# A change to a kernel

A Trainium2 kernel in Tile. Each change is traced through the code before it is run; then its result is given, and at the end why.

## The inputs

From the reference program:

~~~python
D_MODEL = 2048
BATCH = 1
SEQ = 512
DEPTH = 1
DEC_BATCH = 8
DEC_SEQ = 1
PAST_LEN = 2048
PAGE_SIZE = 128
N_META = 16
HEAD_DIM = 64
N_Q_HEADS = 16
N_KV_HEADS = 4
Q_PER_KV = N_Q_HEADS // N_KV_HEADS
ATTN_WIDTH = N_Q_HEADS * HEAD_DIM
KV_WIDTH = N_KV_HEADS * HEAD_DIM
WINDOW = 128
BLOCK = 128
ROPE_THETA = 10000.0
SSM_WIDTH = D_MODEL // 2
SSM_GROUP = 16
N_SSM_GROUPS = SSM_WIDTH // SSM_GROUP
SSM_STATE = 64
EPS = 1e-6
Q_END = ATTN_WIDTH
K_END = Q_END + KV_WIDTH
V_END = K_END + KV_WIDTH
ZA_END = V_END + ATTN_WIDTH
U_END = ZA_END + SSM_WIDTH
ZS_END = U_END + SSM_WIDTH
GA_END = ZS_END + D_MODEL
IN_WIDTH = GA_END + D_MODEL
IN_SPLITS = (Q_END, K_END, V_END, ZA_END, U_END, ZS_END, GA_END)
kernel_name = "hybrid_swa_sink_s5_meta_decode_step"
~~~

The reference program's inputs, by name, type and shape:

~~~text
x_prompt: float32 [1, 512, 2048]
x_sample: float32 [8, 1, 2048]
cache_win_k: float32 [1, 8, 128, 4, 64]
cache_win_v: float32 [1, 8, 128, 4, 64]
cache_meta_k: float32 [1, 8, 16, 4, 64]
cache_meta_v: float32 [1, 8, 16, 4, 64]
state_ssm_re: float32 [1, 8, 64, 64]
state_ssm_im: float32 [1, 8, 64, 64]
meta_tokens: float32 [16, 2048]
norm_gain: float32 [1, 2048]
w_in: float32 [1, 2048, 8704]
q_norm_gain: float32 [1, 64]
k_norm_gain: float32 [1, 64]
sinks: float32 [1, 16]
a_re: float32 [1, 64, 64]
a_im: float32 [1, 64, 64]
log_dt: float32 [1, 64]
b_re: float32 [1, 64, 64, 16]
b_im: float32 [1, 64, 64, 16]
c_re: float32 [1, 64, 16, 64]
c_im: float32 [1, 64, 16, 64]
d_skip: float32 [1, 1024]
w_glu: float32 [1, 1024, 1024]
b_glu: float32 [1, 1024]
w_attn_out: float32 [1, 1024, 2048]
w_ssm_out: float32 [1, 1024, 2048]
w_out: float32 [1, 2048, 2048]
~~~

## The kernel

This version passes the check below. Parts that the changes do not touch are left out, as marked.

~~~python
import math
from contextlib import ExitStack
import numpy as np
import concourse.bass as bass
import concourse.tile as tile
from concourse import mybir
F32 = mybir.dt.float32
F32R = mybir.dt.float32r
I32 = mybir.dt.int32
AF = mybir.ActivationFunctionType
ALU = mybir.AluOpType
AX = mybir.AxisListType
P = 128
L = 66
NB = 2
NC = 132
CH = 268
def bc(ap, axis, n):
    a = ap.unsqueeze(axis)
    s = list(a.shape)
    s[axis] = n
    return a.to_broadcast(s)
class Mostly:
    def __init__(self, a, b):
        self.a, self.b = a, b
    def __getattr__(self, name):
        return getattr(self.a if name in ("tensor_tensor", "tensor_scalar", "tensor_copy", "memset") else self.b, name)
def acc_exp(v, pool, out, x, n):
    c = pool.tile([P, n], F32, name="ex_c")
    k = pool.tile([P, n], F32, name="ex_k")
    r = pool.tile([P, n], F32, name="ex_r")
    q = pool.tile([P, n], F32, name="ex_q")
    ki = pool.tile([P, n], I32, name="ex_i")
# ... lines 34 to 46 left out
def cmul(v, pool, out, a, br, bi, sh, tag):
    n = int(np.prod(sh))
    pat = {1: "p (r a) -> p r a", 2: "p (r a b) -> p r a b"}[len(sh)]
    kw = dict(zip("ab", sh))
    t1 = pool.tile([P, 2 * n], F32, name=tag + "1").rearrange(pat, r=2, **kw)
    t2 = pool.tile([P, 2 * n], F32, name=tag + "2").rearrange(pat, r=2, **kw)
    v.tensor_tensor(out=t1, in0=a, in1=bc(br, 1, 2), op=ALU.mult)
    v.tensor_tensor(out=t2, in0=a, in1=bc(bi, 1, 2), op=ALU.mult)
    v.tensor_tensor(out=out[:, 0], in0=t1[:, 0], in1=t2[:, 1], op=ALU.subtract)
    v.tensor_tensor(out=out[:, 1], in0=t1[:, 1], in1=t2[:, 0], op=ALU.add)
KEPT = (("prm", (3, 32)), ("lam", (2, 32)), ("lamp", (2, 4, 32)), ("Fk", (8, 32)), ("nF", (2, 32)), ("r4", (32,)),
        ("T6", (2, 32, 6)), ("T11", (2, 32, 11)), ("car", (2, 32)))
NKEPT = sum(int(np.prod(s)) for _, s in KEPT)
def shaped(ap, sh):
    n = "abc"[:len(sh)]
    return ap if len(sh) == 1 else ap.rearrange(f"p ({' '.join(n)}) -> p {' '.join(n)}", **dict(zip(n, sh)))
class Places:
    def __init__(self, flats, spots):
        self.free, self.spots, self.at = [[f, 0] for f in flats], dict(spots), {}
    def take(self, n):
        for f in self.free:
            if f[1] + n <= f[0].shape[1]:
                f[1] += n
                return f[0][:, f[1] - n:f[1]]
        raise ValueError("no place")
    def tile(self, shape, dt, name=None):
        n = int(np.prod(shape[1:]))
        if name not in self.at:
            spot = self.spots.get(name)
            if spot:
                base, o = spot
                if base not in self.at:
                    self.at[base] = self.take(self.spots[base, "size"])
                self.at[name] = self.at[base][:, o:]
            else:
                self.at[name] = self.take(n)
        t = self.at[name][:, 0:n]
        return shaped(t if dt == F32 else t.bitcast(dt), shape[1:])
# ... lines 85 to 98 left out
def kept(ap):
    r, o = {}, 0
    for nm, sh in KEPT:
        n = int(np.prod(sh))
        r[nm] = shaped(ap[:, o:o + n], sh)
        o += n
    r["Fre"], r["nFre"], r["nFim"] = r["Fk"][:, 0], r["nF"][:, 0], r["nF"][:, 1]
    return r
def ssm_prep(nc, K, tmp, psum, dram, R, ident, a_prm, later):
# ... lines 108 to 110 left out
    are, aim, ldt = prm[:, 0], prm[:, 1], prm[:, 2]
    dt = tmp.tile([P, 32], F32, name="dt")
    acc_exp(v, tmp, dt, ldt, 32)
    yield 3.0
    x = tmp.tile([P, 32], F32, name="xr")
    v.tensor_tensor(out=x, in0=are, in1=dt, op=ALU.mult)
    rho = tmp.tile([P, 32], F32, name="rho")
    acc_exp(v, tmp, rho, x, 32)
    th = tmp.tile([P, 32], F32, name="th")
# ... lines 120 to 122 left out
    n = tmp.tile([P, 2, 32], F32, name="sc_n")
    k = tmp.tile([P, 2, 32], F32, name="sc_k")
    r = tmp.tile([P, 2, 32], F32, name="sc_r")
    s = tmp.tile([P, 2, 32], F32, name="sc_s")
    q = tmp.tile([P, 2, 32], F32, name="sc_q")
# ... lines 128 to 149 left out
    e1 = tmp.tile([P, 2, 32], F32, name="e1")
# ... lines 151 to 154 left out
    g = tmp.tile([P, 2, 32], F32, name="f_g")
    m2 = tmp.tile([P, 32], F32, name="f_m")
    t = tmp.tile([P, 32], F32, name="f_t")
# ... lines 158 to 163 left out
    naim = tmp.tile([P, 32], F32, name="f_n")
    v.tensor_scalar(out=naim, in0=aim, scalar1=-1.0, scalar2=None, op0=ALU.mult)
    Fq = tmp.tile([P, 2, 32], F32, name="f_q")
# ... lines 167 to 180 left out
    ft = psum.tile([P, 512], F32, name="tr")
    fts = tmp.tile([P, 2, P], F32, name="fts")
# ... lines 183 to 189 left out
    FD = dram.tile([8, 32, P], F32, name="FD")
# ... lines 191 to 197 left out
    def norm(z, sh, tag):
        nn = int(np.prod(sh))
        a = tmp.tile([P, 2 * nn], F32, name=tag + "a").rearrange("p (r a) -> p r a", r=2)
        zz = z.rearrange("p r a b -> p r (a b)") if len(sh) == 2 else z
        v.tensor_tensor(out=a, in0=zz, in1=zz, op=ALU.mult)
        v.tensor_tensor(out=a[:, 0], in0=a[:, 0], in1=a[:, 1], op=ALU.add)
        v.tensor_scalar(out=a[:, 0], in0=a[:, 0], scalar1=-0.5, scalar2=1.5, op0=ALU.mult, op1=ALU.add)
        v.tensor_tensor(out=zz, in0=zz, in1=bc(a[:, 0], 1, 2), op=ALU.mult)
    def powers(tab, z, cnt, tag):
# ... lines 207 to 209 left out
        for i in range(3):
            nz = tmp.tile([P, 2, 32], F32, name=f"{tag}z{i}")
# ... lines 212 to 226 left out
    for n in ("z2", "z4"):
        nz = tmp.tile([P, 2, 32], F32, name=n)
# ... lines 229 to 231 left out
    Z = tmp.tile([P, 2, 32], F32, name="Z")
    cmul(v, tmp, Z, zs[2], zs[1][:, 0], zs[1][:, 1], (32,), "c32_")
    Zs = yield from powers(T11, Z, 11, "zb")
    c = tmp.tile([P, 2, 32], F32, name="zc")
    c2 = tmp.tile([P, 2, 32], F32, name="zc2")
# ... lines 237 to 242 left out
def ssm_states(nc, cst, pool, R, a_h0):
    v = nc.vector
    A0, N0 = (cst.tile([P, 32, 2, 8], F32, name=n) for n in ("A0", "N0"))
    nc.sync.dma_start(out=A0, in_=a_h0)
    R["A0"], R["N0"] = A0, N0
    R["sst"] = cst.tile([P, 32, 2, 8], F32, name="sst")
    R["pst"] = cst.tile([P, 32, 2], F32, name="pst")
# ... lines 250 to 253 left out
    t1, t2 = (pool.tile([P, 2, 512], F32, name=n, bufs=1)[:, 0].rearrange("p (a r s) -> p a r s", a=32, r=2) for n in ("rt1", "rt2"))
# ... lines 255 to 260 left out
def ssm_consts(nc, pool, dram, R, D, ub, a_bT, a_bN, a_cT, e32, d_skip, later, free):
    v = nc.vector
    ps = slice(4 * ub, 4 * ub + 4)
    f4 = pool.tile([P, 2, 512], F32, name="f4", bufs=1)
# ... lines 265 to 267 left out
    bN = pool.tile([P, 4, 2, 32], F32, name="bN", bufs=1)
    nc.sync.dma_start(out=bN, in_=a_bN[:, ps])
    c = pool.tile([P, 4, 2, 32], F32, name="c", bufs=1)
# ... lines 271 to 273 left out
    t1 = pool.tile([P, 4, 2, 4, 32], F32, name="ct1", bufs=1)
    t2 = pool.tile([P, 4, 2, 4, 32], F32, name="ct2", bufs=1)
    s1 = pool.tile([P, 4, 2, 32], F32, name="s1", bufs=1)
    s2 = pool.tile([P, 4, 2, 32], F32, name="s2", bufs=1)
    bb = pool.tile([P, 4, 2, 32], F32, name="bb", bufs=1)
    def times(dst, src, x):
        nc.scalar.activation(out=dst, in_=src, func=AF.Copy, scale=x)
# ... lines 281 to 296 left out
    B = pool.tile([P, 2, 512], F32, name="B")
    nc.sync.dma_start(out=B, in_=a_bT[ub])
    CL = pool.tile([P, 4, 2, 5, 32], F32, name="CL")
# ... lines 300 to 302 left out
    r1 = pool.tile([P, 2, 512], F32, name="rt1", bufs=1)
    r2 = pool.tile([P, 2, 512], F32, name="rt2", bufs=1)
# ... lines 305 to 326 left out
    k0 = pool.tile([P, P], F32, name="k0", bufs=1)
    nc.scalar.copy(out=k0[:, 32:P], in_=kp[:, 32:P])
    v.scalar_tensor_tensor(out=k0[:, 0:32], in0=e32, scalar=d_skip[:, ub:ub + 1], in1=kp[:, 0:32], op0=ALU.mult, op1=ALU.add)
    kD = dram.tile([P, P], F32, name="kD4", bufs=2)
# ... lines 331 to 334 left out
    tab = pool.tile([P, 2, 4, L], F32, name="tab")
    x = R["T11"][:, :, ps]
    y = R["T6"][:, :, ps]
    t1 = pool.tile([P, 4, 11, 6], F32, name="rt1", bufs=1)
    t2 = pool.tile([P, 4, 11, 6], F32, name="rt2", bufs=1)
    tv = tab.rearrange("p r a (i j) -> p r a i j", j=6)
    def outer(dst, i, j):
        v.tensor_tensor(out=dst, in0=bc(x[:, i], 3, 6), in1=bc(y[:, j], 2, 11), op=ALU.mult)
# ... lines 343 to 357 left out
def ssm_load(nc, U, uD):
    src = uD.rearrange("(a q) c -> q a c", a=4)
    for r in range(4):
        s, c = divmod(r, 2)
        rows, o = U[32 * r:32 * r + 32], c * CH
        nc.gpsimd.dma_start(out=rows[:, :, 12:8 + NC], in_=src[:, :, o + 8 + 128 * s:o + 136 + 128 * s])
        nc.gpsimd.dma_start(out=rows[:, :, 8:12], in_=src[:, :, o + 4 * s:o + 4 * s + 4])
    for rows, k in ((U[0:32], 0), (U[96:128], 8 + NC)):
        for c in range(2):
            nc.gpsimd.dma_start(out=rows[:, :, k + 4 * c:k + 4 * c + 4], in_=src[:, :, c * CH + 264:c * CH + CH])
def ssm_block(nc, pool, R, D, ub, y_out, later):
    v = nc.vector
    U, T = R["U"][ub % 2], R["T"][ub % 2]
    w = pool.tile([P, NB, 4, 2, L], F32, name="w", bufs=1)
    H = R["H"]
# ... lines 373 to 377 left out
    def place(h, i, e):
        if (h, i) == (1, 0):
            return bu[2][:, 140 * e:140 * e + 140]
        return bu[e][:, 280:420] if h else bu[i][:, 140 * e:140 * e + 140]
# ... lines 382 to 389 left out
    for h in range(2):
        p1 = pool.tile([P, 2, 2, NB, L], F32, name="p1", tag="rt1", bufs=1)
        p2 = pool.tile([P, 2, 2, NB, L], F32, name="p2", tag="rt2", bufs=1)
# ... lines 393 to 408 left out
    for n in range(NB):
        if n:
            g = w[:, n - 1, :, :, L - 1]
            k1 = pool.tile([P, 4, 2], F32, name="k1", bufs=1)
            k2 = pool.tile([P, 4, 2], F32, name="k2", bufs=1)
# ... lines 414 to 422 left out
    for n in range(NB):
        t1 = pool.tile([P, 4, 2, L], F32, name="rt1", bufs=1)
        t2 = pool.tile([P, 4, 2, L], F32, name="rt2", bufs=1)
# ... lines 426 to 445 left out
    ga = pool.tile([P, 4, 140], F32, name="g", bufs=1)
# ... lines 447 to 464 left out
NEG = -1.0e30
def rsqrt_dve(nc, pool, out, v_, shape, tag, end="t", iters=3):
    v = nc.vector
    t = pool.tile(shape, F32, name=tag + end)
    oi, vi = out.bitcast(I32), v_.bitcast(I32)
    v.tensor_scalar(out=oi, in0=vi, scalar1=1, scalar2=None, op0=ALU.arith_shift_right)
    v.tensor_scalar(out=oi, in0=oi, scalar1=-1.0, scalar2=1597463007.0, op0=ALU.mult, op1=ALU.add)
    for _ in range(iters):
        v.tensor_tensor(out=t, in0=v_, in1=out, op=ALU.mult)
        v.scalar_tensor_tensor(out=t, in0=t, scalar=-0.5, in1=out, op0=ALU.mult, op1=ALU.mult)
        v.scalar_tensor_tensor(out=out, in0=t, scalar=1.5, in1=out, op0=ALU.add, op1=ALU.mult)
def sample_heads(nc, pool, dram, smc, idn, raw, rk, rq, ps, later):
    v = nc.vector
    x, sw, rb = (pool.tile([P, 12, 8], F32, name=n, bufs=1) for n in ("x12", "s12", "r12"))
    qs, kvs = (pool.tile([P, n, 8], F32, name=nm, bufs=1) for nm, n in (("qs", 8), ("kvs", 4)))
# ... lines 480 to 508 left out
    qt = pool.tile([64, P], F32, name="qt", bufs=1)
    kt = pool.tile([32, P], F32, name="kt", bufs=1)
    nc.scalar.copy(out=qt, in_=ps[0:64, 0:128])
    nc.scalar.copy(out=kt, in_=ps[0:32, 128:256])
    qD = dram.tile([8, 8, P], F32, name="qD")
    kD = dram.tile([2, 8, 2, P], F32, name="kD")
# ... lines 515 to 520 left out
class Attn:
    def __init__(self, nc, pool, psum, dram, C, oT, gates, raw, rk, rq, later):
        self.nc, self.pool, self.psum, self.dram, self.C, self.oT = nc, pool, psum, dram, C, oT
        self.KH = [pool.tile([P, 4, 144], F32R, name=f"KH{i}", bufs=1) for i in range(4)]
        self.KL = [pool.tile([P, 4, 144], F32R, name=f"KL{i}", bufs=1) for i in range(4)]
        self.VV = pool.tile([P, 4, 256], F32, name="V", bufs=1)
        self.V = [self.VV[:, i] for i in range(4)]
        self.Vm = pool.tile([P, 256], F32, name="Vm", bufs=1)
        self.pm = pool.tile([P, 4, P], F32, name="pm", bufs=1)
        for t in (self.Vm, self.pm):
            nc.gpsimd.memset(t[64:128], 0.0)
        self.raw, self.rk, self.rq, self.gates = raw, rk, rq, gates
        self.QT, self.D = {}, {}
        self.held, self.later = None, later
    def load(self, i, W, row):
        nc, pool = self.nc, self.pool
        cs = slice(CH - W, CH)
        sb = pool.tile([P, 2, W], F32, name="sb")
        nc.sync.dma_start(out=sb, in_=self.raw[i][:, :, cs])
        sw = pool.tile([P, 2, W], F32, name="sw")
# ... lines 541 to 543 left out
        rb = pool.tile([P, 2 * W], F32, name="rb")
# ... lines 545 to 547 left out
    def load_q(self, kv):
        self.pre = [self.load(4 + n, 260, lambda h: self.rq[2 * n + h]) for n in (2 * kv, 2 * kv + 1)]
# ... lines 550 to 568 left out
    def keys(self, k_out):
# ... lines 570 to 572 left out
        for e in range(2):
            sb = yield from self.rope(rows[e], CH, self.C["kg"], self.C["kgs"])
            nc.sync.dma_start(out=k_out[e], in_=sb)
            for h in range(2):
                kv, own = 2 * e + h, slice(64 * h, 64 * h + 64)
                M = bc(sb[own, :, 0:8], 1, 4)
                def tm(t, part):
                    a = t[part]
                    b = a[:, :, 16:144].rearrange("p b (c s i) -> p c b s i", c=2, s=2)
                    return (b[:, 0], b[:, 1], a[:, :, 0:16].rearrange("p b (c i) -> p b c i", c=2))
                T = [sb[own, c, 8:264].rearrange("p (s b i) -> p b s i", s=2, b=4) for c in range(2)]
                KH, KL = self.KH[kv], self.KL[kv]
# ... lines 585 to 592 left out
    def values(self, e):
        nc, pool = self.nc, self.pool
        sb = pool.tile([P, 2, CH], F32, name="sv")
        nc.sync.dma_start(out=sb, in_=self.raw[2 + e])
        yield None
        vb = pool.tile([P, 4, P], F32, name="vb", tag=("po", "pp")[e], bufs=1)
# ... lines 599 to 601 left out
        mt = pool.tile([P, 4, 2, 8], F32, name="mt", bufs=1)
# ... lines 603 to 605 left out
        with self.later():
            ps, pm = (self.psum.tile([P, 512], F32, name=n) for n in ("tr", "wg"))
# ... lines 608 to 614 left out
    def queries(self, kv):
        nc, v = self.nc, self.nc.vector
        for j in range(2):
            sb = yield from self.rope(self.pre[j], 260, self.C["qg"], self.C["qgs"], True)
            for h in range(2):
                q = self.pool.tile([P, 4, P], F32R, name=f"QT{2 * j + h}", bufs=1)
# ... lines 621 to 627 left out
    def scores(self, kv, b):
        nc, pool, v, C = self.nc, self.pool, self.nc.vector, self.C
        KH = self.KH[kv].rearrange("p b k -> p (b k)")
        KL = self.KL[kv].rearrange("p b k -> p (b k)")
        k0 = 144 * (b - 1) + 16 if b else 0
        S = pool.tile([P, 4, 145], F32, name="S")
        nc.gpsimd.tensor_copy(out=S[:, :, 144], in_=C["sink"][:, 4 * kv:4 * kv + 4])
        for j in range(2):
            ps = self.psum.tile([P, 2, 512], F32, name="aux")
# ... lines 637 to 646 left out
    def softmax(self, kv, S):
        nc, pool, v, C = self.nc, self.pool, self.nc.vector, self.C
        m = pool.tile([P, 4], F32, name="m")
        v.tensor_reduce(out=m, in_=S, axis=AX.X, op=ALU.max)
        v.tensor_scalar(out=m, in0=m, scalar1=-0.125, scalar2=None, op0=ALU.mult)
        den = pool.tile([P, 4], F32, name="den")
# ... lines 653 to 656 left out
        Pn = pool.tile([P, 4, P], F32, name="Pn", bufs=1)
        Pm = pool.tile([P, 4, 16], F32, name="Pm", bufs=1)
# ... lines 659 to 662 left out
    def turn(self, kv, b, Pn, Pm):
        nc, pool, v, C = self.nc, self.pool, self.nc.vector, self.C
        ps, pv = (self.psum.tile([P, 512], F32, name=n) for n in ("tr", "wg"))
# ... lines 666 to 668 left out
        po = pool.tile([P, 4, P], F32, name="po", bufs=1)
# ... lines 670 to 674 left out
        if b:
            pp = pool.tile([P, 4, P], F32, name="pp", bufs=1)
# ... lines 677 to 679 left out
    def weigh(self, kv, b, pv, parts):
        nc = self.nc
        for i, (V, pr) in enumerate(parts):
            for e in range(2):
                nc.tensor.matmul(pv[64 * e:64 * e + 64, 0:256], lhsT=V, rhs=pr[:, e::2],
                                 start=(i == 0), stop=(i == len(parts) - 1))
        for x in range(2):
            o, g = (t[:, :, 0:256].rearrange("p c (s b i) -> p b c s i", s=2, b=4)[:, b]
                    for t in (self.oT[:, 2 * kv + x], self.zr[:, x]))
            nc.vector.tensor_tensor(out=o, in0=pv[:, 128 * x:128 * x + 128].rearrange("p (c s i) -> p c s i", c=2, s=2),
                                    in1=g, op=ALU.mult)
    def gate(self, kv):
        self.zr = self.pool.tile([P, 2, 2, 260], F32, name="zr", bufs=1)
        self.nc.sync.dma_start(out=self.zr.rearrange("p x c w -> p x (c w)"),
                               in_=self.gates[2 * kv:2 * kv + 2].rearrange("x p w -> p x w"))
    def blocks(self, kv, last):
        for b in range(4):
# ... lines 697 to 699 left out
            with self.later():
                S = self.scores(kv, b)
# ... lines 702 to 710 left out
            if b == 0:
                self.gate(kv)
                ks = slice(64 * kv, 64 * kv + 64)
                dv = self.pool.tile([P, 3, 64], F32, name="dV", bufs=1)
# ... lines 715 to 720 left out
            with self.later():
                parts = self.turn(*self.held, *self.P)
            yield 0.8
            yield None
            with self.later():
                self.weigh(*self.held, *parts)
    def sample(self, qD, kD, a_sink, a_kc, a_vc):
        nc, pool, v = self.nc, self.pool, self.nc.vector
        qv, vn = (pool.tile([P, 64], F32, name=n, bufs=1) for n in ("qv", "vn"))
        sk = pool.tile([P, 1], F32, name="sk", bufs=1)
        nc.gpsimd.dma_start(out=qv, in_=qD.rearrange("s b (e d) -> (s b e) d", e=2))
        nc.gpsimd.dma_start(out=sk, in_=a_sink)
        for r in range(4):
            nc.gpsimd.dma_start(out=vn[r::4], in_=kD[1].rearrange("s b (e d) -> (s b e) d", e=2))
        NK, CK = 144, 9
        s = pool.tile([P, NK], F32, name="ssc", bufs=1)
        new = kD[0].rearrange("s b (e d) -> (s b e) d", e=2)
        for c in range(16):
            t = pool.tile([P, CK, 64], F32, name="cache")
            n = CK if c < 15 else CK - 1
            nc.gpsimd.dma_start(out=t[:, 0:n], in_=a_kc[:, c * CK:c * CK + n])
            if n < CK:
                for r in range(4):
                    nc.gpsimd.dma_start(out=t[r::4, n], in_=new)
            v.tensor_tensor(out=t, in0=t, in1=bc(qv, 1, CK), op=ALU.mult)
            v.tensor_reduce(out=s[:, c * CK:(c + 1) * CK], in_=t, axis=AX.X, op=ALU.add)
            yield 1.5
        m = pool.tile([P, 4], F32, name="m")
        v.tensor_reduce(out=m[:, 0:1], in_=s, axis=AX.X, op=ALU.max)
        v.scalar_tensor_tensor(out=m[:, 0:1], in0=m[:, 0:1], scalar=0.125, in1=sk, op0=ALU.mult, op1=ALU.max)
        v.tensor_scalar(out=m[:, 1:2], in0=m[:, 0:1], scalar1=-1.0, scalar2=None, op0=ALU.mult)
        nc.scalar.activation(out=s, in_=s, func=AF.Exp, bias=m[:, 1:2], scale=0.125, accum_out=m[:, 2:3])
        nc.scalar.activation(out=m[:, 3:4], in_=sk, func=AF.Exp, bias=m[:, 1:2])
        v.tensor_tensor(out=m[:, 2:3], in0=m[:, 2:3], in1=m[:, 3:4], op=ALU.add)
        v.reciprocal(out=m[:, 2:3], in_=m[:, 2:3])
        v.tensor_scalar(out=s, in0=s, scalar1=m[:, 2:3], scalar2=None, op0=ALU.mult)
        o = pool.tile([P, 2, 64], F32, name="o_s", bufs=1)
        for c in range(16):
            t = pool.tile([P, 4, NK - 1], F32, name="cache")
            self.after = nc.gpsimd.dma_start(out=t, in_=a_vc[:, 4 * c:4 * c + 4]).ins
            v.tensor_tensor(out=t, in0=t, in1=bc(s[:, 0:NK - 1], 1, 4), op=ALU.mult)
            v.tensor_reduce(out=o[:, 0, 4 * c:4 * c + 4], in_=t, axis=AX.X, op=ALU.add)
            yield 1.5
        v.scalar_tensor_tensor(out=o[:, 0], in0=vn, scalar=s[:, NK - 1:NK], in1=o[:, 0], op0=ALU.mult, op1=ALU.add)
        v.tensor_copy(out=o[:, 1], in_=o[:, 0])
        yield None
        zs = pool.tile([P, 8, 2, 4], F32, name="zs", tag="qv", bufs=1)
        for c in range(2):
            nc.gpsimd.dma_start(out=zs[:, :, c], in_=self.gates[:, :, 260 * c + 256:260 * c + 260].rearrange("b p w -> p b w"))
        ps = self.psum.tile([P, 2, 512], F32, name="aux")
        with self.later():
            nc.tensor.transpose(out=ps[:, 0, 0:128], in_=o.rearrange("p a d -> p (a d)"), identity=self.C["idn"])
        for e in range(2):
            part = slice(64 * e, 64 * e + 64)
            src = ps[part, 0, 0:128].rearrange("p (c j b e) -> p e b c j", c=2, j=4, e=2)[:, e]
            for c in range(2):
                v.scalar_tensor_tensor(out=self.oT[part, :, c, 256:260], in0=src[:, :, c], scalar=4.0, in1=zs[part, :, c],
                                       op0=ALU.mult, op1=ALU.mult)
        yield 0.0
NUNIT = 176
BUDGET = 5.8
GBUDGET = 0.4
BUDGET2, BUDGET3, BUDGET4 = 5.2, 2.8, 4.2
HIGH = 4000
ATTC = (("kg", 1), ("kgs", 1), ("qg", 1), ("qgs", 1), ("mown", P), ("mprev", P), ("bd64", 4), ("sink", 16))
NXR = 10
NWARM = 9
NA, NQ = 4, 13
XORDER = list(range(16, 24)) + list(range(16)) + list(range(32, 40)) + list(range(24, 32)) + list(range(40, 48))
ORDER1 = [(k, 0) for k in "xuhuhuhhuhhuhhuhhuhhu"]
for _k in "hu":
    for _n, _i in enumerate([i for i, o in enumerate(ORDER1) if o[0] == _k]):
        ORDER1[_i] = (_k, _n)
class Background:
    def __init__(self, tc, lanes=3):
        self.tc, self.after = tc, ()
        self.lanes = [[] for _ in range(lanes)]
        self.credit, self.fair, self.cap = 0.0, True, 3.0
    def add(self, gen, lane=0):
        self.lanes[lane].append(gen)
    def step(self, budget):
        self.credit = min(self.credit, self.cap) + budget
        ways = list(self.lanes)
        while any(ways) and self.credit > 0:
            for q in ways if self.fair else ways[:1]:
                if not q or self.credit <= 0:
                    continue
                try:
                    with ExitStack() as st:
                        for ins in self.after:
                            st.enter_context(self.tc.issue_after(ins))
                        cost = next(q[0])
                except StopIteration:
                    q.pop(0)
                    continue
                if cost is None:
                    ways = [w for w in ways if w is not q]
                    break
                self.credit -= cost
            ways = [w for w in ways if w]
    def drain(self):
        while any(self.lanes):
            self.step(1e6)
        self.credit = 0.0
class Stream:
    def __init__(self, tc, nc, pool, w, ahead=2):
        self.tc, self.nc, self.pool, self.w, self.ahead = tc, nc, pool, w, ahead
        self.made, self.i, self.parts, self.limit = 0, 0, {}, NUNIT
    def tiles(self, i, pool=None):
        raw = (pool or self.pool).tile([P, 8, P], F32, name="raw", bufs=3)
        hi = (pool or self.pool).tile([P, 8, P], F32R, name="whi", bufs=3)
        lo = (pool or self.pool).tile([P, 8, P], F32R, name="wlo", bufs=3)
        self.parts[i] = (hi, lo)
        return raw, hi, lo
    def piece(self, i, t, ks):
        nc = self.nc
        raw, hi, lo = (a[:, ks] for a in t)
        nc.sync.dma_start(out=raw, in_=self.w[i][:, ks])
        nc.scalar.copy(out=hi, in_=raw)
        self.dve = nc.vector.tensor_tensor(out=lo, in0=raw, in1=hi.bitcast(F32), op=ALU.subtract).ins
    def make(self, i):
        with self.tc.high_priority(offset=HIGH):
            self.piece(i, self.tiles(i), slice(0, 8))
    def fill(self, n):
        while self.made < min(self.limit, self.i + n):
            self.make(self.made)
            self.made += 1
    def get(self, ahead=None):
        self.fill(1 + (self.ahead if ahead is None else ahead))
        self.i += 1
        return self.parts.pop(self.i - 1)
class Quads:
    LOADS = (0, 1, 2, None, 3, None, None)
    SUMS = ((), (), ((1, 2),), ((1, 0), (2, 0)), ((1, 3),), (), ())
    SRC = (0, 1, 1, 1, 1, 3, 2)
    def __init__(self, tc, nc, w, first, n, pool, more_raw, more_parts):
        self.tc, self.nc, self.w, self.first, self.n, self.pool = tc, nc, w, first, n, pool
        self.more, self.fourth, self.mr, self.mp = None, None, more_raw, more_parts
        self.loaded, self.made, self.i = 0, 0, 0
        self.raw, self.parts = {}, {}
    def load(self, upto):
        while self.loaded < min(upto, 4 * self.n):
# ... lines 863 to 868 left out
            t = pool.tile([P, 8, P], F32, name="raw", bufs=bufs)
# ... lines 870 to 873 left out
    def make(self, r):
# ... lines 875 to 881 left out
        pool, bufs = (self.pool, 3) if r % (3 + self.mp) < 3 else (self.more, self.mp)
        hi = pool.tile([P, 8, P], F32R, name="whi", bufs=bufs)
        lo = pool.tile([P, 8, P], F32R, name="wlo", bufs=bufs)
        with self.tc.high_priority(offset=HIGH):
# ... lines 886 to 891 left out
    def upto(self, n):
        while self.made < min(7 * self.n, n):
            self.make(self.made)
            self.made += 1
    def get(self, ahead=3):
        self.upto(self.i + 1 + ahead)
        self.i += 1
        return self.parts.pop(self.i - 1)
def trunk(tc, A, O):
    nc = tc.nc
    v = nc.vector
    PS, DR = bass.MemoryType.PSUM, bass.MemoryType.DRAM
    st = ExitStack()
    ent = st.enter_context
    cst = ent(tc.tile_pool(name="cst", bufs=1))
    wp = ent(tc.tile_pool(name="wp", bufs=2))
    ev = ent(tc.tile_pool(name="ev", bufs=2))
    dram = ent(tc.tile_pool(name="dram", bufs=1, space=DR))
    auxc, mmc = (tc.tile_pool(name=n, bufs=b, space=PS) for n, b in (("auxp", 1), ("mmp", 2)))
    aux, mmp = auxc.__enter__(), mmc.__enter__()
    bg = Background(tc)
    bud = [BUDGET]
    ws = Stream(tc, nc, wp, A["w"])
    def const(name, pool=cst, dt=F32, bufs=None):
        t = pool.tile(list(A[name].shape), dt, name="k_" + name, bufs=bufs)
        nc.sync.dma_start(out=t, in_=A[name])
        return t
    R_ = cst.tile([P, 2, CH], F32, name="R")
    at = att = oT = orp = None
    gD = dram.tile([48, P, 520], F32, name="gD")
    yD = dram.tile([8, P, 520], F32, name="yD")
    warm = cst.tile([P, 1], F32, name="warm")
    nc.gpsimd.memset(warm, 0.0)
    nc.scalar.activation(out=warm, in_=warm, func=AF.Tanh)
    xn = tc.tile_pool(name="xn", bufs=1)
    xp = xn.__enter__()
    xh, xl = (xp.tile([P, 8, 3, CH], F32R, name=n) for n in ("xh", "xl"))
    quarter = {}
    def quarters():
        for t, n in ((xh, "xhq"), (xl, "xlq")):
            quarter[id(t)] = xp.tile([P, 8, CH], F32R, name=n)
    quarters()
    def xk(t, kt, c, w0):
        if (kt % 2, c) == (0, 1):
            return quarter[id(t)][:, kt // 2, w0:CH]
        return t[:, kt // 2, (0, 1 + c)[kt % 2], w0:CH]
# ... lines 938 to 953 left out
    def mm(n, hi_of, lo_of, w0, budget=None, after=None, pool=None, name=None):
        ps = pool.tile([P, 2, 512], F32, name=name) if pool else mmp.tile([P, 2, 512], F32, name="mm")
        W = CH - w0
# ... lines 957 to 971 left out
    def mm_x(w0, **kw):
        return mm(2, lambda k, c: xk(xh, k, c, w0), lambda k, c: xk(xl, k, c, w0), w0, **kw)
    def flat(t):
        return t.rearrange("p c w -> p (c w)")
    def halves(t):
        return t.rearrange("p (c w) -> p c w", c=2)
    nx = 0
    def xblock(**kw):
        nonlocal nx
        i, nx = XORDER[nx], nx + 1
        ps = mm_x(8, **kw)
        with tc.high_priority(offset=HIGH):
            evac(i, ps)
    def evac(i, ps, z=None):
        z = z or ev.tile([P, 2, 260], F32, name="z")
        v.tensor_tensor(out=z, in0=ps, in1=R_[:, :, 8:CH], op=ALU.mult)
        if not 16 <= i < 32:
            nc.scalar.activation(out=z, in_=z, func=AF.Tanh, scale=0.5)
        else:
            t = ev.tile([P, 2, 260], F32, name="t")
            nc.scalar.activation(out=t, in_=z, func=AF.Tanh, scale=0.5)
            v.scalar_tensor_tensor(out=z, in0=t, scalar=1.0, in1=z, op0=ALU.add, op1=ALU.mult)
        nc.sync.dma_start(out=gD[i], in_=flat(z))
    with tc.tile_pool(name="xld", bufs=2, side="right") as xld:
        ones = xld.tile([P, P], F32, name="ones", bufs=1)
        v.memset(ones, 1.0)
        wt = aux.tile([P, 512], F32, name="tr")
        for _ in range(NWARM):
            nc.tensor.matmul(wt[:, 0:P], lhsT=ones, rhs=ones, start=True, stop=True)
        acc = xld.tile([P, 2, CH], F32, name="acc", bufs=1)
        def square(kt):
            sq = acc if kt == 0 else xld.tile([P, 2, CH], F32, name="xsq")
            nc.scalar.activation(out=sq, in_=xrs[kt], func=AF.Square)
            if kt:
                v.tensor_tensor(out=acc, in0=acc, in1=sq, op=ALU.add)
        def keep(i, ps):
            t = xld.tile([P, 2, CH], F32, name="xr", bufs=NXR)
            with tc.high_priority(offset=HIGH):
                nc.scalar.copy(out=t[:, :, 0:260], in_=ps)
            early.append((i, t[:, :, 0:260]))
        xrs, early = [], []
        NB0 = 3
        ps3 = [aux.tile([P, 2, 512], F32, name="aux")] + [mmp.tile([P, 2, 512], F32, name="mm") for _ in range(2)]
        gain = cst.tile([P, 16], F32, name="gain")
        pieces = {0: 1, 1: 1, 2: 2, 4: 4, 8: 4, 12: 4}
        for kt in range(16):
            xr = xld.tile([P, 2, CH], F32, name="xr", bufs=NXR)
# ... lines 1019 to 1044 left out
        rp = [aux.tile([P, 512], F32, name=n) for n in ("tr", "wg")]
        toks = [(i, 128 * i, min(128, 2 * CH - 128 * i)) for i in range(5)]
        var = xld.tile([P, 5], F32, name="var", bufs=1)
        rt = xld.tile([P, 5], F32, name="rt", bufs=1)
# ... lines 1049 to 1056 left out
        for i, t0, n in toks:
            dg = xld.tile([P, P], F32, name="dg")
# ... lines 1059 to 1064 left out
        for i, t in early:
            evac(XORDER[i], t)
        nx = NB0 + 2
    C = {"idn": idn}
    e32, dsk, bglu, smc = const("e32"), const("dsk"), const("bglu"), const("smc")
    sp, Ds = None, {}
    ready, done, uDs = -1, 0, {}
    def ssm_sets():
        nonlocal ready
        for ub in range(8):
            Ds[ub] = {}
            yield from ssm_consts(nc, sp, dram, S, Ds[ub], ub, A["bT"], A["bN"], A["cT"], e32, dsk,
                                  lambda: tc.issue_after(bg.last), lambda: ub - 2 not in Ds)
            ready = ub
    def load_u():
        for ub in sorted(uDs):
            if ub < done + 2:
                ssm_load(nc, S["U"][ub % 2], uDs.pop(ub))
    def ssm(ub):
        nonlocal done
        while ready < ub:
            yield None
        yield from ssm_block(nc, sp, S, Ds[ub], ub, yD[ub], lambda: tc.issue_after(bg.last))
        del Ds[ub]
        done = ub + 1
        load_u()
    rawD = dram.tile([12, P, 2, CH], F32, name="rawD")
    skD, rkD = (dram.tile([4, 2 * CH], F32, name=n) for n in ("skD", "rkD"))
    sqD, rqD = (dram.tile([16, 520], F32, name=n) for n in ("sqD", "rqD"))
    C["sel"] = const("sel")
    sqs = []
    def heads(i):
        W = CH if i < 4 else 260
        ps = mm_x(CH - W)
        sb = ev.tile([P, 2, W], F32, name="z")
        with tc.high_priority(offset=HIGH):
# ... lines 1101 to 1105 left out
        sq = ev.tile([P, 2, W], F32, name="t")
        nc.scalar.activation(out=sq, in_=sb, func=AF.Square)
        sqs.append(sq)
        if i % 2:
            if "ax" not in S:
                S["ax"] = aux.tile([P, 2, 512], F32, name="aux")
# ... lines 1112 to 1117 left out
            ss = ev.tile([P, W], F32, name="z")
# ... lines 1119 to 1123 left out
    def head_norms():
        for src, dst, p, n in ((skD, rkD, 67, 32), (sqD, rqD, P, 65)):
            r1 = ev.tile([p, n], F32, name="z")
            r2 = ev.tile([p, n], F32, name="z")
            flat2 = lambda t: t.rearrange("a b -> (a b)").rearrange("(p n) -> p n", n=n)
            nc.sync.dma_start(out=r1, in_=flat2(src))
            v.tensor_scalar(out=r1, in0=r1, scalar1=1.0 / 64, scalar2=1e-6, op0=ALU.mult, op1=ALU.add)
            rsqrt_dve(nc, ev, r2, r1, [p, n], "t", "")
            nc.sync.dma_start(out=flat2(dst), in_=r2)
    smp = []
    def samples():
        smp.extend((yield from sample_heads(nc, sp, dram, smc, C["idn"], rawD, rkD, rqD, S["ax"][:, 1, P:],
                                            lambda: tc.issue_after(bg.last))))
    def product(bank, W, x, first, ps=range(8)):
        for p in ps:
            for (wt, e, f, l) in ((W[0], 0, True, False), (W[0], 1, False, False), (W[1], 0, False, True)):
                m = nc.tensor.matmul(bank, lhsT=wt[:, p], rhs=x(p, e), start=first and f and p == 0,
                                     stop=l and p == 7, skip_group_check=not first and len(ps) == 8)
        bg.last = m.ins
    def quad(qs, x, banks, y, done, late=False, step=lambda: None):
# ... lines 1144 to 1146 left out
        def keep3(n):
            with tc.high_priority(offset=HIGH):
                nc.scalar.activation(out=kept[n][0], in_=first[n][0], func=AF.Copy, scale=kept[n][1])
        W = [qs.get() for n in range(4)] if late else []
# ... lines 1151 to 1167 left out
        with tc.high_priority(offset=HIGH):
# ... lines 1169 to 1173 left out
        with tc.high_priority(offset=HIGH):
# ... lines 1175 to 1178 left out
        with tc.high_priority(offset=HIGH):
# ... lines 1180 to 1182 left out
    tauc = tc.tile_pool(name="tau", bufs=1, side="right")
    tau = tauc.__enter__()
    tbc = tc.tile_pool(name="tb", bufs=1, side="right")
    tb = tbc.__enter__()
    tt = [tau.tile([P, 2, 4, 260], F32R, name=f"tau{p}") for p in range(8)]
    def taus():
        xgs = []
        def load(p):
            if p < 8:
                xgs.append(tb.tile([P, 2, 2, CH], F32, name="xg", bufs=4))
                nc.sync.dma_start(out=xgs[p], in_=A["x"][:, 2 * p:2 * p + 2])
        for p in range(3):
            load(p)
        yield 0.0
        for p in range(8):
            load(p + 3)
            xg = xgs[p]
            for k in range(2):
                nc.scalar.activation(out=xg[:, k], in_=xg[:, k], func=AF.Copy, scale=gain[:, 2 * p + k:2 * p + k + 1])
            T = tb.tile([P, 4, 260], F32, name="T", bufs=2)
            b = xg.rearrange("p k c w -> p (k c) w")[:, :, 8:CH]
            v.tensor_tensor(out=T[:, 0:3:2], in0=b[:, 0:4:3], in1=bc(b[:, 1], 1, 2), op=ALU.subtract)
            v.scalar_tensor_tensor(out=T[:, 1], in0=T[:, 0], scalar=-1.0, in1=b[:, 3], op0=ALU.mult, op1=ALU.subtract)
            v.tensor_tensor(out=T[:, 3], in0=T[:, 1], in1=b[:, 2], op=ALU.add)
            nc.scalar.copy(out=tt[p][:, 0], in_=T)
            yield 1.6
            v.tensor_tensor(out=tt[p][:, 1], in0=T, in1=tt[p][:, 0].bitcast(F32), op=ALU.subtract)
            yield 1.2
    bg.add(taus())
    qs = Quads(tc, nc, A["w"], ws.i + 2 * NA, NQ, wp, 3, 2)
    ws.limit = qs.first
    for i in range(NA):
        if i == NA - 1:
            bg.drain()
            tbc.__exit__(None, None, None)
            qrc = tc.tile_pool(name="qr", bufs=1, side="right")
            qs.more = qrc.__enter__()
            qs.load(3)
            xblock(after=lambda h: qs.upto(1 + h))
        else:
            xblock()
    mmc.__exit__(None, None, None)
    prc = tc.tile_pool(name="prf", bufs=1, space=PS)
    prp = prc.__enter__()
    def xpart(k, c):
        return lambda p, e: xk((xh, xl)[e], 2 * p + k, c, 8)
    xs = [xpart(0, 0), xpart(1, 0), xpart(1, 1)] + [lambda p, e, n=n: tt[p][:, e, n] for n in range(4)]
    S = {}
    flats = [xp.tile([P, 8 * CH], F32, name="work", tag=n) for n in ("xhq", "xlq")]
    bg.add(ssm_prep(nc, kept(flats[0][:, 0:NKEPT]), Places([flats[1], flats[0][:, NKEPT:]], spots()), aux, dram, S, C["idn"],
                    A["prm"], lambda: tc.issue_after(bg.last)))
    kD = dram.tile([P, NKEPT], F32, name="kept")
    def again():
        nc.sync.dma_start(out=kD, in_=flats[0][:, 0:NKEPT])
        quarters()
        raw = [qs.more.tile([P, 8, P], F32, name="raw", bufs=3).rearrange("p k n -> p (k n)") for _ in range(3)]
        raw = [raw[n // 3][:, CH * (n % 3):CH * (n % 3) + CH] for n in range(8)]
        for n, r in enumerate(raw):
            nc.sync.dma_start(out=r, in_=A["x"][:, 2 * n, 1])
        yield 0.0
        yield None
        for n, r in enumerate(raw):
            list(xkeep(2 * n, r, 1))
            yield 0.5
    for q in range(NQ):
        if q == NQ - 1:
            bg.drain()
        y = [ev.tile([P, 2, 260], F32, name="zt"[q % 2]) for n in range(2)]
        banks = {k: prp.tile([P, 512], F32, name=f"pr{(q + n) % 4}")[:, 0:260] for n, k in enumerate("bdca")}
        if q == 0:
            banks["b"] = aux.tile([P, 2, 512], F32, name="aux")[:, 0, 0:260]
        i0, nx, nst = nx, nx + 2, 0
        def step():
            nonlocal nst
            nst += 1
            if (q, nst) == (NQ - 1, 3):
                bg.add(again())
            bg.step(GBUDGET if q < NQ - 1 else 1.2)
            if q == NQ - 1:
                if nst == 1:
                    ws.i = ws.made = qs.first + 4 * NQ
                    ws.limit = NUNIT
                if nst > 4:
                    ws.fill(nst - 4)
        quad(qs, xs, [banks[k] for k in "abcd"], y, lambda n: evac(XORDER[i0 + n], y[n], y[n]), step=step)
    prc.__exit__(None, None, None)
    mmc = tc.tile_pool(name="mmp", bufs=2, space=PS)
    mmp = mmc.__enter__()
    qrc.__exit__(None, None, None)
    tauc.__exit__(None, None, None)
    bg.drain()
    scst = tc.tile_pool(name="scst", bufs=1, side="right")
    sc = scst.__enter__()
    kt_ = sc.tile([P, NKEPT], F32, name="kept")
    nc.sync.dma_start(out=kt_, in_=kD)
    S.update(kept(kt_))
    for n_, (kind, n) in enumerate(ORDER1):
        kw = {} if n_ else dict(pool=aux, name="aux")
        if kind == "x":
            xblock(**kw)
            continue
        if kind == "h":
            heads(n)
            if n == 11:
                head_norms()
                bg.add(samples(), lane=2)
            continue
        if sp is None:
            spool = tc.tile_pool(name="ssm", bufs=2, side="right")
            sp = spool.__enter__()
            S["T"] = [sp.tile([P, 4, P], F32, name="T") for _ in range(2)]
            S["U"] = [sp.tile([P, 4, 16 + NC], F32, name="U") for _ in range(2)]
            for T, U in zip(S["T"], S["U"]):
                for t in (T[32:64, :, 0:32], T[64:128, :, 0:64], T[96:128, :, 64:96], U[32:64, :, 0:8], U[64:128, :, 0:8],
                          U[0:64, :, 8 + NC:], U[64:96, :, 8 + NC:]):
                    nc.gpsimd.memset(t, 0.0)
            S["H"] = sp.tile([P, 4, 2, 9 + NC], F32, name="H", bufs=1)
            S["d0"] = [sp.tile([P, 8, L], F32, name="d0") for _ in range(2)]
            for t in (S["H"][:, :, :, 8], *(d[:, :, 0] for d in S["d0"])):
                nc.gpsimd.memset(t, 0.0)
            S["ax"] = S.get("ax") or aux.tile([P, 2, 512], F32, name="aux")
            S["bu"] = [aux.tile([P, 512], F32, name=n) for n in ("tr", "wg")] + [S["ax"][:, 0]]
            S["kp"] = S["ax"][:, 1, 0:P]
            bg.add(ssm_states(nc, sc, sp, S, A["h0"]), lane=1)
            bg.add(ssm_sets(), lane=1)
        ps = mm_x(0, **kw)
        uf = sp.tile([P, 2, CH], F32, name="uf", bufs=1)
        with tc.high_priority(offset=HIGH):
            v.tensor_tensor(out=uf, in0=ps, in1=R_, op=ALU.mult)
        uD = dram.tile([P, 2 * CH], F32, name="uD", bufs=8)
# ... lines 1313 to 1316 left out
    def attention():
# ... lines 1318 to 1324 left out
        orp = ent(tc.tile_pool(name="orp", bufs=1, side="right"))
        oT = orp.tile([P, 8, 2, 260], F32, name="oT")
        att = tc.tile_pool(name="att", bufs=2, side="right")
# ... lines 1328 to 1337 left out
        C["neg"] = ap.tile([P, 1], F32, name="neg", bufs=1)
        nc.gpsimd.memset(C["neg"], NEG)
        at = Attn(nc, ap, aux, dram, C, oT, gD[24:32], rawD, rkD, rqD, lambda: tc.issue_after(bg.last))
# ... lines 1341 to 1357 left out
    bg.fair, bg.cap = False, 2.0
    bud[0] = BUDGET2
    bg.add(attention())
    def part(ts):
        return lambda k, c: ts[k][:, 260 * c:260 * c + 260]
    def pieces(t, n):
        return [t[:, i] for i in range(n)]
    def in_place(name, tags):
        return sum((pieces(xp.tile([P, n, 520], F32R, name=name + t[2:], tag=t), n) for t, n in zip(tags, (12, 4))), [])
    def split(src, hi, lo):
        nc.scalar.copy(out=hi, in_=src)
        v.tensor_tensor(out=lo, in0=src, in1=hi.bitcast(F32), op=ALU.subtract)
    def attended():
# ... lines 1371 to 1376 left out
        late = tc.tile_pool(name="late", bufs=1, side="right")
        a2 = late.__enter__().tile([P, 16, 520], F32R, name="A2")
# ... lines 1379 to 1383 left out
    late, parts = None, {}
    while nx < 47:
        xblock()
    ps = mmp.tile([P, 2, 512], F32, name="mm")
# ... lines 1388 to 1392 left out
    with tc.high_priority(offset=HIGH):
# ... lines 1394 to 1401 left out
    with tc.high_priority(offset=HIGH):
        evac(47, ps[:, :, 0:260])
    bud[0] = BUDGET3
    v.tensor_scalar(out=bglu, in0=bglu, scalar1=0.5, scalar2=None, op0=ALU.mult)
    Y2 = in_place("Y2", ("xh", "xhq"))
    for b in range(8):
        yr = ev.tile([P, 520], F32, name="t")
        zr = ev.tile([P, 520], F32, name="z")
# ... lines 1410 to 1413 left out
        with tc.high_priority(offset=HIGH):
            t = ev.tile([P, 2, 260], F32, name="t")
            nc.scalar.activation(out=t, in_=ps, func=AF.Tanh, scale=0.25, bias=bglu[:, b:b + 1])
            v.scalar_tensor_tensor(out=zr, in0=flat(t), scalar=1.0, in1=zr, op0=ALU.add, op1=ALU.mult)
            split(zr, Y2[b], Y2[8 + b])
    bud[0] = BUDGET4
    sD = dram.tile([16, P, 520], F32, name="sD")
    for i in range(16):
        gs = ev.tile([P, 2, 260], F32, name="t")
        nc.sync.dma_start(out=flat(gs), in_=gD[i])
        ps = mm(1, part(Y2), part(Y2[8:]), 8)
        with tc.high_priority(offset=HIGH):
            z = ev.tile([P, 2, 260], F32, name="z")
# ... lines 1427 to 1431 left out
    cbp = ent(tc.tile_pool(name="cbp", bufs=1))
    cb = []
    qs = Quads(tc, nc, A["w"], NUNIT, 8, wp, 4, 2)
    qs.fourth = ent(tc.tile_pool(name="fourth", bufs=1))
    for i in range(16):
        p = i // 2
        ga = ev.tile([P, 2, 260], F32, name="t")
        nc.sync.dma_start(out=flat(ga), in_=gD[32 + i])
        sd = ev.tile([P, 2, 260], F32, name="z")
        nc.sync.dma_start(out=flat(sd), in_=sD[i])
        if i % 2 == 0:
            T0 = cbp.tile([P, 4, 260], F32, name="T0")
# ... lines 1444 to 1448 left out
        with tc.high_priority(offset=HIGH):
# ... lines 1450 to 1453 left out
            c = (cbp if p else orp).tile([P, 2, 7, 260], F32R, name=f"cb{p}", tag=f"cb{p}" if p else "oT")
            cb.append(c)
            nc.scalar.copy(out=c[:, 0, 0:3], in_=T0[:, 0:3])
            T1 = cbp.tile([P, 4, 260], F32, name="T1")
# ... lines 1458 to 1464 left out
    qs.more = ent(tc.tile_pool(name="rwp", bufs=1, side="right"))
    mmc.__exit__(None, None, None)
    prc = tc.tile_pool(name="prp", bufs=1, space=PS)
    prp = prc.__enter__()
    for j in range(0, 16, 2):
        xr, y = [], []
        for n in range(2):
            xr.append(ev.tile([P, 2, 260], F32, name="t"))
            nc.sync.dma_start(out=xr[n], in_=A["x"][:, j + n, :, 8:CH])
            y.append(ev.tile([P, 2, 260], F32, name="z"))
        banks = {k: prp.tile([P, 512], F32, name=f"pr{(j // 2 + n) % 4}")[:, 0:260] for n, k in enumerate("bdca")}
        if j == 0:
            banks["b"] = aux.tile([P, 2, 512], F32, name="aux")[:, 0, 0:260]
        def done(n):
            v.scalar_tensor_tensor(out=y[n], in0=y[n], scalar=1.0 / 16, in1=xr[n], op0=ALU.mult, op1=ALU.add)
            nc.sync.dma_start(out=O["y"][j + n], in_=flat(y[n]))
# ... lines 1481 to 1484 left out
def _cols():
    import numpy as np
    halves = []
    for c in range(2):
        t = [np.arange(2 * s + c, 528, 4) for s in range(2)]
        halves += [t[0][:4], t[1][:4], t[0][4:], t[1][4:], np.arange(528 + 4 * c, 532 + 4 * c)]
    return np.concatenate(halves)
# ... lines 1492 to 1509 left out
def _layout(i):
# ... lines 1511 to 1514 left out
    X = np.concatenate([i["meta_tokens"], i["x_prompt"][0], i["x_sample"][:, 0]])
    h["x"] = cc(X[_cols()].T.reshape(16, P, 2, CH).transpose(1, 0, 2, 3))
    h["gain"] = cc(i["norm_gain"][0].reshape(16, P).T)
    def units(w, a, b):
        w = w[:, a:b]
        nk, nb = w.shape[0] // 1024, w.shape[1] // P
        return w.reshape(nk, 8, P, nb, P).transpose(3, 0, 2, 1, 4).reshape(nb * nk, P, 1024)
# ... lines 1522 to 1525 left out
    def quads(m):
        n = m.shape[1] // 256
        m = m.reshape(8, 2, P, n, 2, P).transpose(3, 4, 1, 2, 0, 5)
        return np.stack([m[:, 0, 0], m[:, 1, 1], m[:, 1, 0], m[:, 0, 1]], 1).reshape(4 * n, P, 1024)
    xw = np.concatenate([w[:, a:b] for a, b in ((6656, 8704), (3584, 4608), (1536, 2560), (4608, 6656))], 1)
    xw = xw.reshape(2048, 48, P)[:, XORDER]
    x = list(np.concatenate([gs, zs, za, ga]).reshape(48, 2, P, 1024)[XORDER])
    n0 = 5 + NA
    parts = [np.stack([x.pop(0) for _ in range(3)], 1).reshape(6, P, 1024)] + [x.pop(0) for _ in range(n0 - 3)]
    parts.append(quads(xw[:, n0:n0 + 2 * NQ].reshape(2048, 256 * NQ)))
    del x[:2 * NQ]
    heads = np.concatenate([k, va, q])
    for kind, n in ORDER1:
        parts.append(x.pop(0) if kind == "x" else (u if kind == "u" else heads)[2 * n:2 * n + 2])
    parts += x + [units(i["w_glu"][0], 0, 1024)]
# ... lines 1541 to 1553 left out
    h["ssk"] = cc(np.tile(i["sinks"][0], 8)[:, None])
# ... lines 1555 to 1559 left out
    def st(a):
        return a[0].reshape(32, 2, 64).transpose(1, 2, 0).reshape(P, 32)
# ... lines 1562 to 1578 left out
_OUTS = {"y": (16, P, 520), "k": (2, P, 2, CH), "v": (2, P, 2, CH), "pst": (P, 32, 2), "sst": (P, 32, 2, 8),
# ... lines 1580 to 1599 left out
def kernel(**inputs):
# ... lines 1601 to 1604 left out
    A, O = {}, {}
    for k, a in arrays.items():
        A[k] = nc.dram_tensor("in_" + k, a.shape, mybir.dt.from_np(a.dtype), kind="ExternalInput").ap()
    for k, s in _OUTS.items():
        O[k] = nc.dram_tensor("out_" + k, s, F32, kind="ExternalOutput").ap()
# ... lines 1610 to 1614 left out
~~~

## The check

Each version is built for the chip and then run in the instruction-level simulator with its race detector on. The run must end, and the outputs must be finite and agree with the reference within bounds. A version can fail by a data race, a semaphore race, a deadlock, NaN or inf, wrong values, a read of memory that it has not written, or a refusal by the build. The simulator fills memory that was never written with NaN and refuses most reads of bytes that still belong to an earlier tile. Tile gives a tile its slot at its first write; tiles of one tag take their slots in the order in which the code first writes them, while other ready work may be reordered; a deadlock over slots is found when the kernel is built.

## Change 1, to the kernel above

~~~diff
--- before.py
+++ after.py
@@ -778,16 +778,16 @@
                                        op0=ALU.mult, op1=ALU.mult)
         yield 0.0
 NUNIT = 176
-BUDGET = 5.8
+BUDGET = 7.4
 GBUDGET = 0.4
-BUDGET2, BUDGET3, BUDGET4 = 5.2, 2.8, 4.2
+BUDGET2, BUDGET3, BUDGET4 = 7.4, 4.0, 5.8
 HIGH = 4000
 ATTC = (("kg", 1), ("kgs", 1), ("qg", 1), ("qgs", 1), ("mown", P), ("mprev", P), ("bd64", 4), ("sink", 16))
 NXR = 10
 NWARM = 9
-NA, NQ = 4, 13
+NA, NQ = 4, 16
 XORDER = list(range(16, 24)) + list(range(16)) + list(range(32, 40)) + list(range(24, 32)) + list(range(40, 48))
-ORDER1 = [(k, 0) for k in "xuhuhuhhuhhuhhuhhuhhu"]
+ORDER1 = [(k, 0) for k in "uhuuhuuhuhuhuhhhhhhh"]
 for _k in "hu":
     for _n, _i in enumerate([i for i, o in enumerate(ORDER1) if o[0] == _k]):
         ORDER1[_i] = (_k, _n)
~~~

### Trace

1. The diff, in order.
   - `BUDGET` goes 5.8 to 7.4 and `BUDGET2, BUDGET3, BUDGET4` to 7.4, 4.0, 5.8. This changes how much background code is emitted per product.
   - `NQ` goes 13 to 16: three more trips of the quad loop, and `quads(...)` and `Quads` grow. It touches `ev` tags "z" and "t", banks `pr0..pr3`, and `gD`.
   - `ORDER1` loses its leading "x" and is reordered. It touches PSUM tag "aux", `uf`, `uD` and the weight order.

2. Do the counts hold? The new string has u = 8 and h = 12, as before. Blocks: `nx = NB0 + 2` = 5, plus `NA` = 4 gives 9, plus 2·16 = 32 gives 41. No x follows in `ORDER1`. `while nx < 47` then makes 6, and block 47 is the special one. Formerly it was 9 + 26 + 1 = 36, then 11. Both reach 47.

3. Do the weights match? Host side: 9 blocks give 18 units, quads give 4·16 = 64, u and heads 40, the remaining 7 x blocks 14. The sum is 136; before it was 18 + 52 + 40 + 26 = 136. The glu gives 8 more, and `NUNIT` need not move. On the device, `ws.i = qs.first + 4 * NQ` = 18 + 64 = 82, the same point as the host layout.

4. First trip of `ORDER1`: `n_ == 0` carries `dict(pool=aux, name="aux")`, now on kind "u". That branch calls `S["ax"] = ... aux.tile(..., name="aux")`, then `ps = mm_x(0, **kw)` takes a second tile of the one-slot tag. Does the long-lived tile block `ps`? A slot is given at first write. The branch writes memsets into T, U, H and d0, not into `S["ax"]`, and the generators are only added. If `ps` is written first, `S["ax"]` waits for the `uf` evacuation, which needs no background work. If a background step wrote `S["ax"]` first, it would lock. The place of the step in `mm` is left out, so this stays undecided.

5. Attention gates: `gD[24:32]` are positions 32..39 of `XORDER`, all emitted by the quads now (positions 9..40). They are written earlier than before, so this read is served.

6. From `ORDER1` on, with two halves a block, 21·2·5.8 + 11·2·5.2 is about 358 of credit before the glu. Now 20·2·7.4 + 6·2·7.4 is about 385. The background is not starved by this sum; the waits inside `attention` are left out.

7. Quad loop slots. The code is `y = [ev.tile([P, 2, 260], F32, name="zt"[q % 2]) for n in range(2)]`, and `ev` has `bufs=2`. Even q puts both outputs on "z", odd q puts both on "t". `done` calls `evac(XORDER[i0 + n], y[n], y[n])`. For 16 <= i < 32, `evac` also takes `t = ev.tile([P, 2, 260], F32, name="t")`, and `v.scalar_tensor_tensor(out=z, in0=t, ...)` reads it before `z` is stored.
   - q = 0: positions 9, 10 are blocks 1, 2, with no extra t.
   - q = 11: positions 31, 32 are blocks 39, 24, y on "t". Only n = 1 needs t; y[0] needs none, so its slot can free itself after its DMA.
   - q = 12: positions 33, 34 are blocks 25, 26, y on "z". Two t slots are free for use. This was the last trip of the passing kernel.
   - q = 13 (new): positions 35, 36 are blocks 27, 28, y on "t". Both need t.
   - q = 14: blocks 29, 30, y on "z", fine.
   - q = 15: blocks 31, 40, y on "t"; n = 0 needs t.

8. Does y[0] still find a slot for its t at q = 13? The two "t" slots hold y[0] and y[1] once both have been written. `t` then waits for one to be released. y[0] is released only after the multiply that reads `t` and the store to `gD`. y[1] is released only after its own `evac`, which also needs a "t" tile. That is a cycle inside the tag.

9. Could y[1] be unwritten when y[0] is finished? The bodies of `quad` are partly left out. Printed: seven products use four banks, and `keep3` copies `first[n][0]` into `kept[n][0]`. No `tile()` call appears in the printed part of `quad`, and the only SBUF destinations passed in are `y`, whose two tiles have four quarters. Three kept partial products need at least two quarters beyond one tile's share, so both tiles are probably written before either result is finished. Trip q = 11 of the old kernel agrees with this reading: it completes if y[0] finishes first.

10. Weighing. Counts, units and gate order close. The `S["ax"]` ordering is a possible slot lock. The first fault likely met is q = 13, where two silu blocks sit on tag "t" and each needs a third slot of a two-slot tag. Such a slot cycle is found at the build, before any value is computed. What keeps it from certainty is the unseen write order in `quad`. The forecast is a deadlock over slots.

Verdict before the run: it deadlocks (chance of passing: 9 in 100).

### Result

The version deadlocked.

~~~text
DeadlockException: Deadlock detected!
Tile t_4850 (needed by I-4851, InstActivation from kernel.py::992) is waiting for a slot of tag 't' (without tag= or offset=, a tile's tag is its name) of pool 'ev' (bufs=2); all of that tag's slots are held by t_4660, t_4661.
Tile whi_5583 (needed by I-5586, InstTensorCopy from kernel.py::839) is waiting for a slot of tag 'whi' (without tag= or offset=, a tile's tag is its name) of pool 'wp' (bufs=3); all of that tag's slots are held by whi_5228, whi_5369, whi_5487.
Tile raw_5796 (needed by I-5799, InstDMACopy from kernel.py::838) is waiting for a slot of tag 'raw' (without tag= or offset=, a tile's tag is its name) of pool 'wp' (bufs=3); all of that tag's slots are held by raw_5582, raw_5652, raw_5724.
If the tiles on a line above must be live at the same time, raise bufs= for their tag or give some of them another tag.
  line 1610, in kernel: with tile.TileContext(nc, schedule_with_timeline_sim=True) as tc:
~~~

## Trying a fix

Steps 7 and 8 found it: `t_4850`, the scratch of `evac`, waits on tag 't' of `ev`, held by `t_4660` and `t_4661`, the pair `y` at q = 13. The `whi` and `raw` waits likely follow. Scratch needs the other tag; step 4's "aux" pair is separated too.

~~~diff
--- before.py
+++ after.py
@@ -983,5 +983,5 @@
         with tc.high_priority(offset=HIGH):
             evac(i, ps)
-    def evac(i, ps, z=None):
+    def evac(i, ps, z=None, tag="t"):
         z = z or ev.tile([P, 2, 260], F32, name="z")
         v.tensor_tensor(out=z, in0=ps, in1=R_[:, :, 8:CH], op=ALU.mult)
@@ -989,5 +989,5 @@
             nc.scalar.activation(out=z, in_=z, func=AF.Tanh, scale=0.5)
         else:
-            t = ev.tile([P, 2, 260], F32, name="t")
+            t = ev.tile([P, 2, 260], F32, name="t", tag=tag)
             nc.scalar.activation(out=t, in_=z, func=AF.Tanh, scale=0.5)
             v.scalar_tensor_tensor(out=z, in0=t, scalar=1.0, in1=z, op0=ALU.add, op1=ALU.mult)
@@ -1265,5 +1265,5 @@
                 if nst > 4:
                     ws.fill(nst - 4)
-        quad(qs, xs, [banks[k] for k in "abcd"], y, lambda n: evac(XORDER[i0 + n], y[n], y[n]), step=step)
+        quad(qs, xs, [banks[k] for k in "abcd"], y, lambda n: evac(XORDER[i0 + n], y[n], y[n], "tz"[q % 2]), step=step)
     prc.__exit__(None, None, None)
     mmc = tc.tile_pool(name="mmp", bufs=2, space=PS)
@@ -1278,5 +1278,5 @@
     S.update(kept(kt_))
     for n_, (kind, n) in enumerate(ORDER1):
-        kw = {} if n_ else dict(pool=aux, name="aux")
+        kw = {} if n_ or kind == "u" else dict(pool=aux, name="aux")
         if kind == "x":
             xblock(**kw)
~~~

On odd trips the scratch now takes tag "z", whose older tiles need only their stores to `gD`; on even trips it keeps "t". No slot is added, so space is unchanged. The first "u" product moves to `mmp`, leaving "aux" to `S["ax"]`. The main risk is a wait hidden in `attention` or the left-out background code, under the new order and budgets, which this deadlock came before. A pass is more likely than not. Chance of passing: 72 in 100.

The patched version passed the check.

The run confirms that scratch on the opposite tag ends the slot cycle; the patched version was not run on a chip. It cures the fault and keeps every line of the change. On the odd trips that take scratch, it now waits for older "z" tiles to be stored, no longer for a slot of "t". The "aux" hunk was not tested alone: it rests on the left-out body of `mm`, and moves the first "u" product from `aux` to `mmp`.

## Why change 1 failed

The deciding rule, stated by the message, is that a tile waits while all slots of its tag are held; a scratch tile therefore cannot share a tag with outputs that fill it and are released only after the scratch is read. `NA, NQ = 4, 16` set this off. Before it, no odd trip had two blocks needing scratch, and the last trip had its outputs on "z".

On a chip. The build stops while the instructions are being ordered, so no program exists and nothing reaches a chip.

The trace in hindsight. The forecast was right. Steps 7 and 8 decided it: block numbers per trip, then three tiles wanted on a two-slot tag. One count in step 9 is false: each `[P, 2, 260]` output holds two of the four quarters, so three kept partial products need at least one quarter beyond one tile's share, not two; its conclusion that both tiles are written is unaffected. Step 5 says too much where it has all eight gate blocks written earlier than before: blocks 24, 25 and 26 were already made in trips q = 11 and q = 12 of the passing kernel, and block 27 directly after them, by the leading "x" of its `ORDER1`; only blocks 28 to 31 clearly move earlier. Step 9 rested on the left-out body of `quad` for both `y` tiles being written before the first evacuation; the message, with two adjacent `t` tiles holding the slots, supports that. The possible lock of step 4 between `S["ax"]` and `ps` on tag "aux" is not settled: the patched version gives `ps` a tile of `mmp` instead, so its pass does not show whether the pair would have locked. The waits inside `attention`, left open in step 6, did not stop the patched version, which keeps the new budgets and order.

To carry over. When a change alters which items the trips of a loop handle, list them for each trip and count, against the slots of each tag, the tiles that must be live together, including scratch tiles that a helper takes only for some items.
